# A change to a kernel

A Trainium2 kernel in raw Bass. Each change is traced through the code before it is run; then its result is given, and at the end why.

## The inputs

From the reference program:

~~~python
D_MODEL = 2048
BATCH = 1
SEQ = 512
DEPTH = 1
CHUNK = 64
Q_BLOCK = 128
D_MIX = D_MODEL
FOX_WIDTH = D_MIX // 2
GLA_WIDTH = D_MIX - FOX_WIDTH
FOX_HEAD_DIM = 128
FOX_HEADS = FOX_WIDTH // FOX_HEAD_DIM
GLA_HEADS = 4
GLA_DV = GLA_WIDTH // GLA_HEADS
GLA_DK = GLA_DV // 2
GLA_KEY_WIDTH = GLA_HEADS * GLA_DK
GLA_GATE_RANK = 16
GLA_GATE_TEMP = 16.0
D_FF = 4 * D_MODEL
N_MOD = 6
EPS = 1e-6
IN_SIZES = (FOX_WIDTH, FOX_WIDTH, FOX_WIDTH, FOX_HEADS,
            GLA_KEY_WIDTH, GLA_KEY_WIDTH, GLA_WIDTH, GLA_GATE_RANK, GLA_WIDTH)
IN_OFFSETS = tuple(int(o) for o in np.cumsum(IN_SIZES)[:-1])
D_IN_PROJ = int(sum(IN_SIZES))
kernel_name = "hymba_fox_gla_sandwich_adaln_block"
_drawn_inputs = setup_inputs
def setup_inputs(seed: int = 0) -> dict:
    key = jax.random.key(seed)
    ks = jax.random.split(key, 20)
    nrm = lambda k, shape, s: jax.random.normal(k, shape, jnp.float32) * s
    gain = lambda k, shape: 1.0 + nrm(k, shape, 0.02)
    L = DEPTH
    return {
        "x": nrm(ks[0], (BATCH, SEQ, D_MODEL), 1.0),
        "c": nrm(ks[1], (BATCH, D_MODEL), 1.0),
        "w_ada": nrm(ks[2], (L, D_MODEL, N_MOD * D_MODEL), 0.5 * D_MODEL ** -0.5),
        "b_ada": nrm(ks[3], (L, N_MOD * D_MODEL), 0.02),
        "g_pre_mix": gain(ks[4], (L, D_MODEL)),
        "g_post_mix": gain(ks[5], (L, D_MODEL)),
        "w_in": nrm(ks[6], (L, D_MODEL, D_IN_PROJ), D_MODEL ** -0.5),
        "b_fgate": 2.0 + nrm(ks[7], (L, FOX_HEADS), 0.1),
        "w_gla_a2": nrm(ks[8], (L, GLA_GATE_RANK, GLA_KEY_WIDTH), GLA_GATE_RANK ** -0.5),
        "b_gla_a2": nrm(ks[9], (L, GLA_KEY_WIDTH), 0.02),
        "g_fox_out": gain(ks[10], (L, FOX_HEADS, FOX_HEAD_DIM)),
        "g_gla_out": gain(ks[11], (L, GLA_HEADS, GLA_DV)),
        "w_out": nrm(ks[12], (L, D_MIX, D_MODEL), D_MIX ** -0.5),
        "g_pre_mlp": gain(ks[13], (L, D_MODEL)),
        "g_post_mlp": gain(ks[14], (L, D_MODEL)),
        "w_mlp_in": nrm(ks[15], (L, D_MODEL, D_FF), D_MODEL ** -0.5),
        "w_mlp_out": nrm(ks[16], (L, D_FF, D_MODEL), D_FF ** -0.5),
    }
def setup_inputs(seed=0):
    import zlib
    import numpy as np
    out = dict(_drawn_inputs(seed))
    spreads = {}
    factors = {'g_pre_mix': 6.624,
     'g_post_mix': 21.421,
     'b_fgate': 6.149,
     'b_gla_a2': 8.0,
     'g_fox_out': 200.0,
     'g_gla_out': 70.855,
     'g_pre_mlp': 84.828,
     'g_post_mlp': 106.097}
    for name, (base, spread) in spreads.items():
        noise = np.random.default_rng([zlib.crc32(name.encode()), seed]).standard_normal(out[name].shape)
        drawn = base * np.exp(spread * noise) if base else spread * noise
        out[name] = __import__('jax').numpy.asarray(drawn.astype(out[name].dtype))
    for name, factor in factors.items():
        out[name] = (out[name] * factor).astype(out[name].dtype)
    return out
~~~

## The kernel

This version passes the check below. Parts that the changes do not touch are left out, as marked.

~~~python
from contextlib import ExitStack
import numpy as np
import concourse.bass as bass
from concourse import mybir
F32 = mybir.dt.float32
F32R = mybir.dt.float32r
ALU = mybir.AluOpType
ACT = mybir.ActivationFunctionType
AX_X = mybir.AxisListType.X
P = 128
KIB = 1024
def build_block(nc, x, c, w_ada, b_ada, g_pre_mix, g_post_mix, w_in, b_fgate, w_gla_a2, b_gla_a2,
                g_fox_out, g_gla_out, w_out, g_pre_mlp, g_post_mlp, w_mlp_in, w_mlp_out, out):
    _, SEQ, D = x.shape
    KT = D // P
    TB = SEQ // P
# ... lines 17 to 72 left out
    with ExitStack() as ctx:
# ... lines 74 to 166 left out
        ident = small("ident", [P, P])
# ... lines 168 to 197 left out
        bank = [pair[b // 2][:, b % 2, :] for b in range(8)]
        BA, BB = bank[6], bank[7]
# ... lines 200 to 211 left out
        am_in = [sem(f"am_in{s}") for s in range(4)]
# ... lines 213 to 219 left out
        out_done = sem("out_done")
# ... lines 221 to 251 left out
        am_sum = sem("am_sum")
# ... lines 253 to 357 left out
            return half_at[n, 1] + 1
        B11, B21, B22, B12, NEXT = range(5)
        ROLE_OF_T = (B12, B22, B11, B21)
        raw_at = [(2, 0, 3, 1, 4)]
        for u in range(UNITS):
            q = raw_at[u]
            raw_at.append((q[NEXT], q[B22], q[B11], q[B12], q[B21]))
        def raw_of(u, p):
            if p == P6:
                return v_sum
            return v_raw[raw_at[u][{P1: B11, P3: B22, P2: B21, P7: B12, P5: B11, P4: B21}[p]]]
        raw_uses = [[(u, role) for u in range(UNITS + 1) for role in range(4) if raw_at[u][role] == s]
                    for s in range(5)]
        def raw_arrived(u, role):
            s = raw_at[u][role]
            return v_in[s], 32 * (raw_uses[s].index((u, role)) + 1)
        hid_at = [HID_SLOT[i] for i in range(7)] + [7]
        while len(hid_at) < 7 * SETS:
            hid_at.append(hid_at[len(hid_at) - 8])
        hid_uses = [[o for o in range(7, 7 * SETS) if hid_at[o] == q] for q in range(8)]
        def hid_arrived(o):
            q = hid_at[o]
            return hop_in[q], 32 * (hid_uses[q].index(o) + 1)
        def hid_part(t, q):
            if q == 7:
                return t[:, 14:16, :]
            return t[:, 0:14, :].rearrange("p (l s) n -> p l s n", l=2)[:, :, q, :]
        def blocks_of(q):
            return (FBS - 2, FBS - 1) if q == 0 else (2 * q - 2, 2 * q - 1)
        def psum_of(u, p):
            if p == P2 and u == 0:
                return Q
            return {P1: X, P2: X, P3: W, P6: Y, P5: Y, P7: Q, P4: Q}[p]
        diag = v_sum[:, 0, 0:P]
        def out_psum(cg):
            return pair[(X, W)[cg // 2]][:, cg % 2, :]
        def quarters(dc):
            return y_t1[:, :, dc, :], y_t1[:, :, 2 + dc, :], y_t2[:, :, dc, :], y_t2[:, :, 2 + dc, :]
# ... lines 396 to 401 stand in the diff
        def gates_read(block):
            return 3 * block + 1
# ... lines 404 to 409 stand in the diff
        a2_split, A2_SPLIT = fill_x_lo, 2 * len(SPLIT_UNITS) + 1
        def halves_of(i, part):
            return 3 * i + part + 1
        def tile_count(r, b):
            return r * (TILES - 1) + b + 1
        def gla_tile_count(r, b):
            return r * (GLA_TILES - 1) + (FOX_GROUPS + b + 1)
        def group_view(t):
            return t[:, 0:2 * TILES * P].rearrange("p (k n) -> p k n", k=2)
        def gla_view(t):
            return group_view(t)[:, :, 0:GLA_TILES * P]
        def whole_view(t):
            return t[:, :]
        def wide_view(t):
            return t[:, :].rearrange("p (k n) -> p k n", k=4)
        block = ctx.enter_context(nc.Block())
        @block.sync
        def _(sp):
            def slot_free(m):
                sp.wait_ge(hi_done, m - 1)
                sp.wait_ge(lo_done, m - 1)
            def load_fox(r, mm, wait=True):
                if wait:
                    slot_free(r * MM_G + mm)
                dst = group_view(w_raw[mm % 2])
                for k in range(2):
                    src = w_in_t[:, 2 * mm + k, 0:3 * FOX_WIDTH].rearrange("p (s n) -> p s n", s=3)
                    to = dst[:, k, :].rearrange("p (s n) -> p s n", s=3)
                    for part in (slice(0, 2), slice(2, 3)):
                        sp.dma_start(to[:, part, :], src[:, part, bass.ds(r * 2 * P, 2 * P)])\
                            .then_inc(w_in_s[mm % 2], 16)
            def load_gla(h, mm):
                slot_free((FOX_GROUPS + h) * MM_G + mm)
                dst = group_view(w_raw[mm % 2])
                k = slice(2 * mm, 2 * mm + 2)
                for t, col, step, width in ((GK, GK_COL, GLA_DK, GLA_DK), (GV0, GV_COL, GLA_DV, GLA_DV)):
                    sp.dma_start(dst[:, :, t * P:t * P + width],
                                 w_in_t[:, k, bass.ds(h * step + col, width)]).then_inc(w_in_s[mm % 2], 16)
# ... lines 448 to 484 left out
                    sp.dma_start(hid_part(hid_r[h], q).bitcast(F32), src).then_inc(hop_in[q], 16)
            def load_x1(role):
                t = ROLE_OF_T.index(role)
                s = raw_at[UNITS][role]
                sp.dma_start(v_raw[s][:, :, :].rearrange("p h n -> p (h n)"), x1_t[:, t, :]).then_inc(x1_in[t], 16)
            def load_ada(summed, col_a, col_b):
                for u, col in enumerate((col_a, col_b)):
                    sp.wait_ge(ada_acc[u], summed)
                    sp.dma_start(ada0[u][:, :, :], w_ada_t[:, :, bass.ds(col, P)]).then_inc(ada_in[u], 16)
            def load_f(f, i):
                sp.wait_ge(am_used, f * F_ITEMS + (F_USED + i - 1))
                for part, col in enumerate((SCALE_F, SHIFT_F)):
                    sp.dma_start(af_item[i % 2][:, :, part, :],
                                 w_ada_t[:, 2 * i:2 * i + 2, bass.ds(f * 512 + col, 512)]).then_inc(am_in[i % 2], 16)
            def load_g(h, i):
                sp.wait_ge(am_used, h * G_ITEMS + (G_USED + i - 1))
                for part in range(2):
                    k = 4 * i + 2 * part
                    sp.dma_start(ag_item[i % 2][:, 2 * part:2 * part + 2, :],
                                 w_ada_t[:, k:k + 2, bass.ds(h * 512 + GATE_M, 512)]).then_inc(am_in[i % 2], 16)
            def load_g_rows(h, dst):
                for n, (row, col) in enumerate(((b_ada, GATE_M), (g_post_mix, 0))):
                    sp.dma_start(dst[:, n, :], row[0:1, bass.ds(h * 512 + col, 512)].to_broadcast([P, 512]))\
                        .then_inc(bg_in, 16)
            def load_a2(cols):
                for row in GATE_ROWS:
                    sp.dma_start(a2h[row:row + RANK, :], w_gla_a2[0, :, cols]).then_inc(a2_in, 16)
            def load_gate(q, k, col, g_post):
                load_ada(q, k * 2 * P + col, k * 2 * P + col + P)
                sp.wait_ge(ada_col, q)
                sp.dma_start(bg_bc[:, 0, :], b_ada[0:1, bass.ds(k * 2 * P + col, 2 * P)].to_broadcast([P, 2 * P]))\
                    .then_inc(bg_in, 16)
                sp.dma_start(bg_bc[:, 1, :], g_post[0:1, bass.ds(k * 2 * P, 2 * P)].to_broadcast([P, 2 * P]))\
                    .then_inc(bg_in, 16)
            def load_am(n):
                if n >= 4:
                    sp.wait_ge(am_used, items_used(n - 3))
                block, i = divmod(n, 4)
# ... lines 523 to 530 stand in the diff
                if block == 0:
                    sp.wait_ge(wm_zero, 2)
                k = slice(4 * block, 4 * block + 4)
                sp.dma_start(wm_raw[:, k, 0:RANK], w_in_t[:, k, GA_COL:GA_COL + RANK]).then_inc(fill_in[block], 16)
                sp.dma_start(wm_raw[:, k, 32:32 + FOX_HEADS], w_in_t[:, k, FF_COL:FF_COL + FOX_HEADS])\
                    .then_inc(fill_in[block], 16)
            sp.dma_start(rows_c[:, :], c[0:1, :].rearrange("o (k p) -> (o k) p", p=P)).then_inc(c_in, 16)
            for t in range(TB):
                load_x(t)
            for block in range(S_BLOCKS):
                for n in range(4 * block, 4 * block + 4):
                    load_am(n)
                load_wm(block)
                for u in (2 * block, 2 * block + 1):
                    load_fill(u)
            load_fox(0, 0, wait=False)
            sp.dma_start(b_fg[32:40, :], b_fgate.rearrange("o h -> h o")).then_inc(bfg_in, 16)
            FOX_AFTER = {17: (1,), 23: (2,), 25: (3,), 28: (4,), 30: (5, 6), 31: (7,)}
            for n in range(16, 32):
                load_am(n)
                for mm in FOX_AFTER.get(n, ()):
                    load_fox(0, mm, wait=mm > 1)
            def load_cumb(f):
                sp.wait_ge(ev_act, 3 * f + 1)
                for n in range(2):
                    sp.dma_start(cumb[n][:, :], cum_dram[bass.ds(2 * f + n, 1), :].to_broadcast([P, SEQ]))\
                        .then_inc(cumb_in, 16)
            F_AT = {0: (0,), 1: (1,), 2: (2, 3), 4: (4,), 5: (5,), 6: (6,), 7: (7,)}
            G_AT = {0: 0, 1: 1, 4: 2, 5: 3}
            with sp.Fori(1, FOX_GROUPS) as r:
                for mm in range(MM_G):
                    load_fox(r, mm)
                    if mm == 1:
                        sp.wait_ge(cum_out, 16)
                        load_cumb(r - 1)
                    for i in F_AT.get(mm, ()):
                        load_f(r - 1, i)
                    if mm == 1:
# ... lines 569 to 633 left out
                def next_operand(i):
                    sp.wait_ge(v_used, product_end(n + i))
                    load_hidden(7 * group + 8 + i)
                if u:
                    sp.wait_ge(v_lo, product_end(n - 7 + P4))
                load_next(u + 1, B11)
                if first and group < SETS - 1:
                    if u:
                        sp.wait_ge(v_used, product_end(n - 7 + P4))
                    load_hidden(7 * group + 7)
                if last:
                    next_operand(P1)
                sp.wait_ge(v_lo, product_end(n + P3))
                sp.wait_ge(t_dve, 2 * u + 2)
                sp.wait_ge(t_pool, 2 * u + 1)
                load_next(u + 1, B21)
                if last:
                    next_operand(P3)
                    next_operand(P2)
                sp.wait_ge(v_lo, product_end(n + P7))
                load_next(u + 1, B12)
                if last:
                    next_operand(P6)
                sp.wait_ge(v_lo, product_end(n + P5))
                load_next(u + 1, B22)
                if last:
                    next_operand(P7)
                    next_operand(P5)
            def store_row(t):
                s = raw_at[UNITS][ROLE_OF_T[t]]
                sp.dma_start(out_t[:, t, :], v_raw[s][:, :, :].rearrange("p h n -> p (h n)")).then_inc(out_done, 16)
            sp.wait_ge(o_ready, 1)
            store_row(2)
            sp.wait_ge(o_row, CG)
            store_row(3)
            sp.wait_ge(o_ready, 2)
            store_row(0)
            for half in range(2):
# ... lines 672 to 678 stand in the diff
                pe.matmul(dst, a[0], b[0], start=start, stop=False, skip_group_check=onto)
                pe.matmul(dst, a[0], b[1], start=False, stop=False, skip_group_check=onto)
                return pe.matmul(dst, a[1], b[0], start=False, stop=stop, skip_group_check=onto)
            def group_steps(r, first, slot, tiles):
                for k in range(KT):
                    s, m = (k // 2) % 2, r * MM_G + k // 2
                    hi, lo = group_view(w_hi[s])[:, k % 2, :], group_view(w_lo[s])[:, k % 2, :]
                    if k % 2 == 0:
                        pe.wait_ge(hi_done, m + 1)
                        pe.wait_ge(lo_done, m + 1)
                    if first:
                        slot(2 * k)
                        pe.wait_ge(mod_lo, k + 1)
                    for b in range(tiles):
                        if k == 0 and first and b < GLA_HEADS:
                            pe.wait_ge(fill_park, b + 1)
                        elif k == 0 and not first:
                            pe.wait_ge((ev_act, ev_dve)[b % 2], r * 3 - 2 + b // 2)
                        cols = slice(b * P, b * P + P)
                        last = split_mm(bank[b][:, :], (hi[:, cols], lo[:, cols]),
                                        (in_hi[:, k, :], in_lo[:, k, :]), k == 0, k == KT - 1)
                        if k == KT - 1 and b < tiles - 1:
                            last.then_inc(tile_sum, 1)
                        if b == tiles - 1 and k % 2:
                            last.then_inc(w_used, 1)
                        if not first and b == 2:
                            slot(2 * k)
                    if not first:
                        slot(2 * k + 1)
            def query_columns():
                pe.wait_ge(gq_used, KT)
                for h in range(GLA_HEADS):
                    pe.matmul(BA[:, 8 + h:9 + h], gq_acc[:, h * P:h * P + P], ones[:, 0:1], start=True, stop=True)
            def f_columns(f):
                pe.wait_ge(am_used, f * F_ITEMS + (F_USED + F_ITEMS))
                for part in range(2):
                    for j in range(4):
                        last = pe.matmul(BA[:, 4 * part + j:4 * part + j + 1], af_acc[:, part, j * P:j * P + P],
# ... lines 717 to 727 left out
            def fox_value(f, half):
                if half == 0:
# ... lines 730 to 733 left out
                for t in range(TB):
                    last = pe.transpose((BB, BA)[half][:, t * P:t * P + P], grp[:, VA + half, t * P:t * P + P], ident[:, :])
                last.then_inc(fox_v_tr, 1)
            def fox_logit(f, j):
# ... lines 738 to 743 left out
                pe.matmul(BA[:, 0:(i + 1) * P], grp[:, q_tile, i * P:i * P + P], grp[:, k_tile, 0:(i + 1) * P],
                          start=True, stop=True).then_inc(fox_qk, 1)
            def fox_slot(s, f):
# ... lines 747 to 750 left out
                if s % 3 == 2 and 5 <= s <= 26:
# ... lines 752 to 757 left out
                    for t in range(j % TB + 1):
                        last = pe.transpose(BB[:, t * P:t * P + P], prob[:, t * P:t * P + P], ident[:, :])
                    last.then_inc(fox_p_tr, 1)
                if s % 3 == 1 and 7 <= s <= 28:
# ... lines 762 to 766 left out
                    for t in range(i + 1):
                        last = pe.matmul(BB[:, 0:P], prob_t[:, t * P:t * P + P], fv_tok[:, j // TB, t, :],
# ... lines 769 to 773 left out
            def fox_out_transpose(f, j):
                pe.wait_ge(fox_norm, 8 * f + j + 1)
                return pe.transpose(BB[:, P:2 * P], f_o[:, :], ident[:, :])
            def gla_slot(s, h, last_head=False):
                if s == 0:
# ... lines 779 to 784 left out
                    pe.matmul(BA[:, :], a2_r[:, :], ga_r[:, :], start=True, stop=True).then_inc(gla_z, 1)
                if s in (1, 3):
                    if s == 3:
                        pe.wait_ge(gla_v_tok, 2 * h + 1)
                    for t in range(TB):
                        last = pe.transpose(BB[:, t * P:t * P + P], grp[:, GV0 + s // 2, t * P:t * P + P], ident[:, :])
                    last.then_inc(gla_v_tr, 1)
                if s == 8:
                    pe.wait_ge(gla_kd, h + 1)
                    for t in range(TB):
                        last = pe.transpose(BA[:, t * P:t * P + P], g_e[:, t * P:t * P + P], ident[:, :])
                    last.then_inc(gla_k_tr, 1)
                if s in (10, 13):
                    if s == 10:
                        pe.wait_ge(gla_k_tok, h + 1)
                    else:
                        pe.wait_ge(gla_state, 2 * h + 1)
                    for n in range(4):
                        t, rows = (n + 4 * (s == 13)) // 2, slice(CHUNK * (n % 2), CHUNK * (n % 2) + CHUNK)
                        last = pe.matmul((BA, BB)[n % 2][:, (n // 2) * GLA_DV:(n // 2 + 1) * GLA_DV],
                                         kd_tok[rows, t, :], gv_tok[rows, t, :], start=True, stop=True)
                    last.then_inc(gla_u, 1)
                if s in (16, 17):
                    if s == 16:
                        pe.wait_ge(gla_state, 2 * h + 2)
                    for n in range(4):
                        ch = n + 4 * (s == 17)
                        rows = slice(CHUNK * (n % 2), CHUNK * (n % 2) + CHUNK)
                        last = pe.matmul((BA, BB)[s - 16][rows, (n // 2) * GLA_DV:(n // 2 + 1) * GLA_DV],
                                         grp[:, GQ, ch * CHUNK:ch * CHUNK + CHUNK], states[:, ch, :],
                                         start=True, stop=True)
                    last.then_inc(gla_o, 1)
                if s in (23, 24):
                    if s == 23:
                        pe.wait_ge(gla_norm, h + 1)
                    half = s - 23
                    for t in range(TB):
                        last = pe.transpose((BA, BB)[half][:, t * P:t * P + P],
                                            g_o[:, t, half * P:half * P + P], ident[:, :])
                    last.then_inc(gla_o_tr, 1)
                if s == 28 and not last_head:
                    pe.wait_ge(gla_cat, 2 * h + 1)
                    g_rows(h, BA, gg_hi)
            pe.wait_ge(consts, 1)
            pe.wait_ge(c_in, 16)
            pe.transpose(BB[:, 0:KT], rows_c[:, :], ident[0:KT, 0:KT]).then_inc(c_steps, 1)
# ... lines 831 to 836 stand in the diff
                    pe.wait_ge(rows_steps, COLS_READY)
                if k >= TILES:
                    pe.wait_ge(xt_act, k - TILES + 1)
                for t in range(TB):
                    last = pe.transpose(bank[k % TILES][:, t * P:t * P + P], x_raw[:, t, k * P:k * P + P], ident[:, :])
                last.then_inc(x_tr, 1)
            def sum_columns(block):
                pe.wait_ge(am_used, items_used(4 * block + 4))
                if block:
                    pe.wait_ge(am_col, block)
                for j in range(4):
                    col = block // S_BLOCKS * 4 + j
# ... lines 849 to 855 stand in the diff
                split = u in SPLIT_UNITS
                if split:
                    i = SPLIT_UNITS.index(u)
                    pe.wait_ge(fill_w_lo, i + 1)
                for k in (2 * u, 2 * u + 1):
                    if k in FILL_SUMS:
                        sum_columns(FILL_SUMS[k])
                    if split:
                        pe.wait_ge(fill_x_lo, 2 * i + k % 2 + 1)
                    for h in range(GLA_HEADS):
                        if split:
                            last = split_mm(bank[h][:, :], (fill_hi[i % 2][:, k % 2, h, :], fill_lo[u][:, k % 2, h, :]),
                                            (in_hi[:, k, :], in_lo[:, k, :]), k == 0, k == KT - 1)
                        else:
                            last = pe.matmul(bank[h][:, :], fill_w[u][:, k % 2, h, :], in_tmp[:, k, :],
                                             start=(k == 0), stop=(k == KT - 1))
                        if k == KT - 1:
                            last.then_inc(fill_used, 1)
                if u < MM_G - 1:
                    last.then_inc(fill_used, 1)
            for block in range(S_BLOCKS):
                pe.wait_ge(fill_in[block], 64)
                for k in range(4 * block, 4 * block + 4):
                    pe.wait_ge(fill_tmp, k + 1)
                    last = pe.matmul(BB[0:40, :], wm_raw[:, k, :], in_tmp[:, k, :], start=(k == 0), stop=(k == KT - 1))
                last.then_inc(fill_used, 1)
                fill_unit(2 * block)
                fill_unit(2 * block + 1)
            FOX_SUMS = {6: S_BLOCKS + 1, 14: S_BLOCKS + 2, 22: S_BLOCKS + 3}
            def start_slot(s):
                if s in FOX_SUMS:
                    sum_columns(FOX_SUMS[s])
                if s == 28:
                    pe.wait_ge(g_ready, 1)
                    pe.matmul(BA[0:40, 8:9], g_sum[:, :], ones[:, 0:1], start=True, stop=True).then_inc(misc_sum, 1)
            group_steps(0, True, start_slot, TILES)
            def fox_slots(f, gates=False):
                def slot(s):
# ... lines 894 to 901 left out
            def first_fox_slot(s):
                if s == 0:
                    pe.wait_ge(fz_steps, CUM_READY)
                    for t in range(TB):
                        last = pe.transpose(BA[:, t * FOX_HEADS:(t + 1) * FOX_HEADS],
                                            f_z[32:40, t * P:t * P + P], ident[32:40, 32:40])
# ... lines 908 to 918 left out
            def x1_transpose(n):
# ... lines 920 to 928 left out
                for t in range(cols.start // P, cols.stop // P):
                    last = pe.transpose(bank[4 + n % 4][:, t * P:t * P + P], y[:, t, k * P:k * P + P], ident[:, :])
# ... lines 931 to 1022 left out
            for i, (n, h) in enumerate(halves):
                u, p = n // 7, n % 7
                _, dc, group = unit_at[u]
# ... lines 1026 to 1032 left out
                if u and first and h == 0:
                    done, count = hid_arrived(o)
                    pe.wait_ge(done, count)
# ... lines 1036 to 1067 left out
            for cg in range(CG):
                pe.matmul(out_psum(cg), ident[:, :], x1_row[:, cg // 2, cg % 2 * 512:cg % 2 * 512 + 512],
# ... lines 1070 to 1074 left out
        def _(act):
# ... lines 1076 to 1094 left out
            def ada_times_c(q, half):
                if half == 0:
                    act.wait_ge(ada_in[0], 16 * (q - Q_GF + 1))
                for k in range(half * KT // 2, (half + 1) * KT // 2):
                    last = act.activation(ada0[0][:, k, :], ada0[0][:, k, :], ACT.Copy,
                                          scale=c_act[:, k:k + 1])
                if half:
# ... lines 1102 to 1110 left out
            def fox_slot(s, f):
                if s == 1:
                    act.wait_ge(fox_v_tr, 2 * f + 1)
                    act.activation(fv_tok[:, 0, :, :], BB[:, :].rearrange("p (t d) -> p t d", t=TB), ACT.Copy)\
                        .then_inc(fox_v_tok, 1)
                    act.wait_ge(fox_v_tr, 2 * f + 2)
                    act.activation(fv_tok[:, 1, :, :], BA[:, :].rearrange("p (t d) -> p t d", t=TB), ACT.Copy)\
# ... lines 1118 to 1131 left out
                if s % 3 == 0 and 6 <= s <= 27:
# ... lines 1133 to 1137 left out
                    act.activation(prob_t[:, 0:n], BB[:, 0:n], ACT.Copy).then_inc(fox_p_tok, 1)
# ... lines 1139 to 1144 left out
            def gla_slot(s, h):
# ... lines 1146 to 1148 left out
                if s in (2, 4):
                    half = s // 2 - 1
                    act.wait_ge(gla_v_tr, 2 * h + s // 2)
                    act.activation(gv_tok[:, :, half * P:half * P + P],
                                   BB[:, :].rearrange("p (t d) -> p t d", t=TB), ACT.Copy).then_inc(gla_v_tok, 1)
# ... lines 1154 to 1162 left out
                if s == 9:
                    act.wait_ge(gla_k_tr, h + 1)
                    act.activation(kd_tok[:, :, :], BA[:, :].rearrange("p (t d) -> p t d", t=TB), ACT.Copy)\
                        .then_inc(gla_k_tok, 1)
                if s in (17, 18):
                    n = s - 17
                    act.wait_ge(gla_o, 2 * h + n + 1)
                    act.activation(g_o[:, 2 * n:2 * n + 2, :],
                                   (BA, BB)[n][:, :].rearrange("p (t d) -> p t d", t=2), ACT.Copy,
# ... lines 1172 to 1186 left out
            act.activation(c_act[:, :], BB[:, 0:KT], ACT.Exp, scale=-1.0).then_inc(c_steps, 1)
            act.wait_ge(c_steps, C_ACT)
            def scale_x(t):
                act.wait_ge(x_rstd, t + 1)
                act.activation(x_raw[:, t, :], x_raw[:, t, :], ACT.Copy, scale=rstd[:, t:t + 1]).then_inc(xn_ready, 1)
            for t in range(TB):
                act.wait_ge(x_in[t], 16)
                if t:
                    act.drain()
                act.activation(x_junk[:, :], x_raw[:, t, :], ACT.Square, accum_out=ss[:, t:t + 1]).then_inc(x_ss, 1)
            for t in range(TB // 2, TB):
                scale_x(t)
            for k in range(KT):
                act.wait_ge(x_tr, k + 1)
                act.activation(xn_t[:, k, :], bank[k % TILES][:, :], ACT.Copy).then_inc(xt_act, 1)
            def fill_operand(k):
                act.wait_ge(am_col, k // 4 + 1)
                act.activation(in_tmp[:, k, :], xn_t[:, k, :], ACT.Copy, scale=mod_a[:, k:k + 1]).then_inc(fill_tmp, 1)
            def first_hi(m):
                act.wait_ge(w_in_s[m], arrived_group(0, m))
                act.wait_ge(fill_used, fill_read(4 * m + 1))
                act.activation(group_view(w_hi[m]), group_view(w_raw[m]), ACT.Copy).then_inc(hi_done, 1)
            def modulate(k):
                act.wait_ge(am_col, S_BLOCKS + k // 4 + 1)
                act.wait_ge(fill_used, fill_read(k // 2))
                act.activation(in_tmp[:, k, :], xn_t[:, k, :], ACT.Identity, scale=mod_a[:, k:k + 1],
                               bias=mod_b[:, k:k + 1]).then_inc(mod_tmp, 1)
                act.wait_ge(mod_tmp, k + 1)
                act.activation(in_hi[:, k, :], in_tmp[:, k, :], ACT.Copy).then_inc(mod_hi, 1)
            def park(h):
                act.wait_ge(fill_used, FILL_TILE + h)
                act.activation(gg[:, h * 512:h * 512 + 512], bank[h][:, :], ACT.Copy).then_inc(fill_park, 1)
            def fill_w_hi(u):
                i = SPLIT_UNITS.index(u)
                act.wait_ge(fill_in[u // 2], 64)
                if i > 1:
                    act.wait_ge(fill_used, fill_read(SPLIT_UNITS[i - 2]))
                act.activation(fill_hi[i % 2][:, :, :, :], fill_w[u][:, :, :, :], ACT.Copy).then_inc(fill_halves, 1)
            def fill_x_hi(k):
                act.wait_ge(fill_tmp, k + 1)
# ... lines 1227 to 1237 stand in the diff
            first_hi(0)
            first_hi(1)
            modulate(0)
            park(0)
            modulate(1)
            for h in range(1, GLA_HEADS):
                park(h)
            for k in range(2, KT):
                modulate(k)
                if k % 2 and k < KT - 1:
                    split_hi((k + 1) // 2, arrived_group(0, (k + 1) // 2), (k + 1) // 2 % 2, group_view)
            split_hi(MM_G, arrived_group(1, 0), 0, group_view)
            act.wait_ge(fz_steps, FZ_ABS)
            act.activation(f_a[32:40, :], f_a[32:40, :], ACT.Exp)
            act.drain()
            act.activation(f_a[32:40, :], f_a[32:40, :], ACT.Ln, bias=1.0).then_inc(fz_steps, 1)
            evict_fox(0)
            act.wait_ge(fz_steps, CUM_READY)
            act.dma_start(cum_dram, f_z[32:40, :]).then_inc(cum_out, 16)
            act.wait_ge(fz_steps, CUMQ_TR)
            act.activation(cumq[:, :, :], BA[:, 0:TB * FOX_HEADS].rearrange("p (t h) -> p t h", t=TB), ACT.Copy)\
                .then_inc(fz_steps, 1)
            act.wait_ge(fz_steps, CUMQ_READY)
            def cat_half(k):
                if k < 12:
                    act.wait_ge(w_used, (GROUPS - 1) * MM_G + k // 2 + 1)
                    if k == 0:
                        act.wait_ge(fox_out, 9 * FOX_GROUPS)
                    if k >= FOX_HEADS:
                        act.wait_ge(gla_cat, k + 1 - FOX_HEADS)
                act.activation(in_hi[:, k, :], cat[:, k, :], ACT.Copy).then_inc(cat_hi, 1)
            CAT_AT = {4 * (k // 2 + 1) + 2 + k % 2: k for k in range(12)}
            def group(r, work, view, last=False):
                for s in range(4 * MM_G):
                    work(s)
                    if last and s in CAT_AT:
                        cat_half(CAT_AT[s])
# ... lines 1275 to 1317 left out
            def square_x1(t, ready, half=None):
                cols = slice(0, D) if half is None else slice(half * D // 2, (half + 1) * D // 2)
                act.wait_ge(x1_ready, ready)
                act.activation(y[:, t, cols], x_res[:, t, cols], ACT.Square,
                               accum_out=ss_x[:, t + (half or 0):t + 1 + (half or 0)]).then_inc(x1_ss, 1)
# ... lines 1323 to 1412 left out
            def raw_ready(u, p, h):
                if p in (P1, P3, P2):
                    done, count = raw_arrived(u, {P1: B11, P3: B22, P2: B21}[p])
                    act.wait_ge(done, count)
# ... lines 1417 to 1433 left out
            def first_copy(p, quarter, done):
                act.wait_ge(v_used, product_end(p))
                act.activation(quarters(0)[quarter], pair[psum_of(0, p)][:, :, :], ACT.Copy).then_inc(done, 1)
            FIRST_COPY = {6: (P1, 0, ev_x), 7: (P3, 1, ev_w), 11: (P6, 2, ev_y), 13: (P7, 3, ev_q)}
            def square_out(k):
                t, cg, done, count = SQUARES[k]
                act.wait_ge(done, count)
# ... lines 1441 to 1448 left out
            SQUARES = []
            for dc, u in ((0, U_DC0), (1, UNITS - 1)):
                c11, c12, c22, c21 = finished(u)
                SQUARES += [(t, cg, done, count) for (done, count), cg, ts in
                            ((c11, dc, (2, 3)), (c12, 2 + dc, (2, 3)), (c22, 2 + dc, (0, 1)), (c21, dc, (0, 1)))
                            for t in ts]
            t, cg, done, count = SQUARES[-1]
            SQUARES[-1] = (t, cg, done, count + 1)
# ... lines 1457 to 1485 left out
        def _(dve):
# ... lines 1487 to 1532 left out
            def f_columns(f, gates):
                dve.wait_ge(am_sum, f + (F_COL + 1))
                if gates:
                    dve.tensor_copy(v_col[:, :], BA[:, 8:8 + GLA_HEADS])
                scale, shift = mod_a[:, bass.ds(f * 4, 4)], mod_b[:, bass.ds(f * 4, 4)]
                dve.tensor_tensor(shift, BA[:, 4:8], cols_a[:, bass.ds(f * 4 + C_SHF, 4)], ALU.add)
                dve.tensor_tensor(scale, BA[:, 0:4], cols_a[:, bass.ds(f * 4 + C_SCF, 4)], ALU.add)
                dve.drain()
                dve.tensor_tensor(scale, scale, cols_a[:, bass.ds(f * 4 + C_GPRE2, 4)], ALU.mult).then_inc(am_col, 1)
            def f_item(f, i, kk):
                dve.drain()
                if kk == 0:
                    dve.wait_ge(am_in[i % 2], f * (32 * F_ITEMS // 2) + (F_IN + 32 * (i // 2 + 1)))
# ... lines 1546 to 1559 left out
            def g_item(h, i, half):
                dve.drain()
                if half == 0:
                    dve.wait_ge(am_in[i % 2], h * (32 * G_ITEMS // 2) + (G_IN + 32 * (i // 2 + 1)))
                total = gg[:, bass.ds(h * 512, 512)]
                for kk in (2 * half, 2 * half + 1):
# ... lines 1566 to 1573 left out
                if half == 1:
# ... lines 1575 to 1595 left out
            def fox_slot(s, f, gates=False):
                if s % 3 == 0 and 3 <= s <= 24:
# ... lines 1598 to 1606 left out
                    dve.tensor_tensor_reduce(logit[:, 0:n], BA[:, 0:n], bias[:, 0:n], 1.0, MASKED,
# ... lines 1608 to 1611 left out
                if s % 3 == 1 and 7 <= s <= 28:
# ... lines 1613 to 1619 left out
                    dve.tensor_scalar(f_o[:, :], BB[:, 0:P], row_inv[:, j:j + 1], None, ALU.mult).then_inc(fox_out, 1)
# ... lines 1621 to 1640 left out
            def fox_store(f, j):
                i, head = j % TB, 2 * f + j // TB
                return dve.tensor_scalar(cat[:, bass.ds(head, 1), i * P:i * P + P].rearrange("p o n -> p (o n)"),
                                         BB[:, P:2 * P], cols_b[:, bass.ds(head + B_GFOX, 1)], None, ALU.mult)
            SIG_AT, SIG_MUL = (14, 21), 22
            def gla_slot(s, h, rows=None):
                if s == 0:
                    dve.drain()
                    dve.wait_ge(gla_z, h + 1)
                    dve.tensor_scalar(g_z[:, :], BA[:, :], cols_b[:, bass.ds(h + B_A2, 1)], None, ALU.add)
# ... lines 1651 to 1674 left out
                if s in (10, 13):
                    n0 = 4 * (s == 13)
                    dve.wait_ge(gla_u, 2 * h + 1 + (s == 13))
                    for n in range(n0, n0 + 4):
                        u = (BA, BB)[n % 2][:, (n - n0) // 2 * GLA_DV:((n - n0) // 2 + 1) * GLA_DV]
# ... lines 1680 to 1686 left out
                    last.then_inc(gla_state, 1)
                    dve.drain()
                if s == 18:
                    dve.wait_ge(gla_o_tok, 2 * h + 2)
                    for t in range(TB):
                        last = dve.tensor_tensor_reduce(g_junk[:, :], g_o[:, t, :], g_o[:, t, :], 1.0 / GLA_DV, EPS,
                                                        ALU.mult, ALU.add, ms[:, t:t + 1])
                        if t < TB - 1:
                            dve.drain()
                    last.then_inc(gla_ss, 1)
                if s == 20:
                    dve.wait_ge(gla_rstd, h + 1)
                    for t in range(TB):
                        last = dve.tensor_scalar(g_o[:, t, :], g_o[:, t, :], rstd[:, t:t + 1], None, ALU.mult)
                    last.then_inc(gla_norm, 1)
                if s in (24, 25):
                    half = s - 24
                    dve.drain()
                    dve.wait_ge(gla_o_tr, 2 * h + half + 1)
                    row = cat[:, bass.ds(h * 2 + (FOX_HEADS + half), 1), :].rearrange("p o n -> p (o n)")
                    dve.scalar_tensor_tensor(row, (BA, BB)[half][:, :], cols_b[:, bass.ds(h * 2 + (B_GGLA + half), 1)],
                                             sig[:, half, :], ALU.mult, ALU.mult).then_inc(gla_cat, 1)
                if rows and s in G_AT:
                    g_item(h, *G_AT[s])
                if rows and s == 26:
                    split_a2(h + 1)
                if rows and s == 26:
                    dve.wait_ge(gg_hi_done, h + GG_HI)
                    gate_lo(h, gg_hi)
                if rows and s == 29:
                    g_rows(h, BA, rows)
            dve.wait_ge(c_steps, C_EXP)
            dve.tensor_scalar(c_act[:, :], c_act[:, :], 1.0, None, ALU.add)
            dve.drain()
            dve.reciprocal(c_act[:, :], c_act[:, :])
            dve.drain()
            dve.tensor_tensor(c_act[:, :], c_act[:, :], BB[:, 0:KT], ALU.mult).then_inc(c_steps, 1)
            dve.drain()
# ... lines 1725 to 1735 stand in the diff
                    if i or j > 1:
                        dve.scalar_tensor_tensor(part, item, c_k, part, ALU.mult, ALU.add).then_inc(am_used, 1)
                    else:
                        dve.tensor_scalar(part, item, c_k, None, ALU.mult).then_inc(am_used, 1)
                if i == 3:
                    dve.wait_ge(am_used, items_used(n) + 4)
                    dve.tensor_tensor(total[:, :], total[:, :], am_odd[:, :], ALU.add).then_inc(am_used, 1)
            def scale_x(t):
                dve.wait_ge(x_rstd, t + 1)
                dve.tensor_scalar(x_raw[:, t, :], x_raw[:, t, :], rstd[:, t:t + 1], None, ALU.mult).then_inc(xn_ready, 1)
            scale_x(0)
            dve.wait_ge(rows_steps, ROWS_TR)
            dve.tensor_copy(cols_a[:, :], bank[5][:, 0:6 * KT])
            dve.tensor_copy(cols_b[:, :], bank[5][:, 128:148])
            dve.drain()
            for col in (C_SCM, C_SCF):
                last = dve.tensor_scalar(cols_a[:, col:col + KT], cols_a[:, col:col + KT], 1.0, None, ALU.add)
            last.then_inc(rows_steps, 1)
            def modulated_lo(k):
                dve.wait_ge(mod_hi, k + 1)
                dve.tensor_tensor(in_lo[:, k, :], in_tmp[:, k, :], in_hi[:, k, :].bitcast(F32),
                                  ALU.subtract).then_inc(mod_lo, 1)
            def fill_weights_lo(u):
                i = SPLIT_UNITS.index(u)
                dve.wait_ge(fill_halves, halves_of(i, 0))
                dve.tensor_tensor(fill_lo[u][:, :, :, :], fill_w[u][:, :, :, :], fill_hi[i % 2][:, :, :, :].bitcast(F32),
                                  ALU.subtract).then_inc(fill_w_lo, 1)
            def fill_pair_lo(u):
                i = SPLIT_UNITS.index(u)
                dve.wait_ge(fill_used, gates_read(u // 2))
                for j in range(2):
                    k = 2 * u + j
                    dve.wait_ge(fill_halves, halves_of(i, 1 + j))
                    dve.tensor_tensor(in_lo[:, k, :], in_tmp[:, k, :], in_hi[:, k, :].bitcast(F32),
                                      ALU.subtract).then_inc(fill_x_lo, 1)
            def first_lo(m):
                dve.wait_ge(hi_done, m + 1)
                dve.wait_ge(fill_used, fill_read(4 * m + 3))
                dve.tensor_tensor(group_view(w_lo[m]), group_view(w_raw[m]), group_view(w_hi[m]).bitcast(F32),
                                  ALU.subtract).then_inc(lo_done, 1)
            def mod_columns(block):
# ... lines 1777 to 1781 left out
                if block < S_BLOCKS:
                    dve.tensor_tensor(mod_a[:, k], BA[:, 0:4], col(C_SCM), ALU.add)
                    dve.drain()
                    dve.tensor_tensor(mod_a[:, k], mod_a[:, k], col(C_GPRE), ALU.mult).then_inc(am_col, 1)
                else:
                    dve.tensor_tensor(mod_b[:, k], BA[:, 4:8], col(C_SHM), ALU.add).then_inc(am_col, 1)
# ... lines 1788 to 1853 left out
            dve.tensor_tensor(g_col[:, :], BA[0:40, 8:9], b_fg[:, :], ALU.add)
            dve.drain()
            dve.tensor_scalar(f_z[32:40, :], BB[32:40, :], g_col[32:40, 0:1], None, ALU.add)
# ... lines 1857 to 1860 left out
            for row in (GATE_ROWS[0], GATE_ROWS[2]):
                dve.tensor_scalar(ga_r[row:row + RANK, :], BB[0:RANK, :], g_col[0:RANK, 0:1], None, ALU.add)
            dve.drain()
            dve.scalar_tensor_tensor(ga_r[GATE_ROWS[1]:GATE_ROWS[1] + RANK, :], BB[0:RANK, :], g_col[0:RANK, 0:1],
# ... lines 1865 to 2047 left out
            def b12_sums(u, third):
                q = raw_at[u]
                if third:
                    done, count = raw_arrived(u, B22)
                    dve.wait_ge(done, count)
# ... lines 2053 to 2055 left out
                else:
                    done, count = raw_arrived(u, B12)
                    dve.wait_ge(done, count)
# ... lines 2059 to 2061 left out
            def seam_b12(h, third=False):
# ... lines 2063 to 2066 left out
                if h == 0:
                    done, count = raw_arrived(0, B12)
                    dve.wait_ge(done, count)
                    dve.wait_ge(v_lo, product_end(P1))
                return dve.tensor_tensor(b11, b11, b12, ALU.subtract)
            def seam_sum(h):
                q = raw_at[0]
                done, count = raw_arrived(0, B22)
                dve.wait_ge(done, count)
# ... lines 2076 to 2179 left out
            dve.tensor_scalar(diag, ident[:, :], rstd[:, 3:4], None, ALU.mult).then_inc(o_diag, 1)
# ... lines 2181 to 2191 left out
        def _(pool):
# ... lines 2193 to 2202 left out
            pool.memset(ident[:, :], 0.0)
            pool.memset(ones[:, :], 1.0)
            pool.drain()
            pool.affine_select(out=ident[:, :], in_=ident[:, :], compare_op=ALU.not_equal, fill=1.0,
# ... lines 2207 to 2257 left out
            def b22_sums(u):
# ... lines 2259 to 2261 left out
                done, count = raw_arrived(u, B22)
                pool.wait_ge(done, count)
# ... lines 2264 to 2310 left out
~~~

## The check

Each version is built for the chip and then run in the instruction-level simulator with its race detector on. The run must end, and the outputs must be finite and agree with the reference within bounds. A version can fail by a data race, a semaphore race, a deadlock, NaN or inf, wrong values, a read of memory that it has not written, or a refusal by the build. The simulator fills memory that was never written with NaN and refuses most reads of bytes that still belong to an earlier tile.

## Change 1, to the kernel above

~~~diff
--- before.py
+++ after.py
@@ -396,6 +396,7 @@
         PIECES = [(slice(h * HALF, (h + 1) * HALF), k) for h in range(2) for k in range(KT // 2)]
         PIECES += [(slice(0, SEQ), k) for k in range(KT // 2, KT)]
         N_PIECES, SECOND, N_SECOND = len(PIECES), KT // 2, KT
+        WARM_X, WARM_SUM, WARM_FILL = 38, 10, 13
         def items_used(n):
             return AM_BLOCK * (n // 4) + 4 * (n % 4)
         SPLIT_UNITS = (1, 3, 5, 7)
@@ -404,6 +405,7 @@
         def fill_read(u):
             return gates_read(u // 2) + 1 + u % 2 if u < MM_G - 1 else FILL_TILE + GLA_HEADS - 1
         FILL_TILE = gates_read(S_BLOCKS - 1) + 2
+        am_tail, OUT_DONE = out_done, 16 + 16 * (TB + 1)
         gg_hi_done, GG_HI = fill_halves, 3 * len(SPLIT_UNITS) + 1
         gg_lo_done, GG_LO = fill_w_lo, len(SPLIT_UNITS) + 1
         ada_split, ADA_SPLIT = fill_x_lo, 2 * len(SPLIT_UNITS) + GLA_HEADS
@@ -523,8 +525,9 @@
                 col = (SCALE_M, SHIFT_M)[block // S_BLOCKS] + block % S_BLOCKS * 512
                 for half in range(2):
                     k = 4 * i + 2 * half
+                    done = am_tail if n == 3 and half else am_in[n % 4]
                     sp.dma_start(am_item[n % 4][:, 2 * half:2 * half + 2, :], w_ada_t[:, k:k + 2, col:col + 512])\
-                        .then_inc(am_in[n % 4], 16)
+                        .then_inc(done, 16)
             def load_x(t):
                 sp.dma_start(x_raw[:, t, :], x_t[:, t, :]).then_inc(x_in[t], 16)
             def load_wm(block):
@@ -672,7 +675,7 @@
                 sp.wait_ge(o_ready, 3 + half)
                 sp.dma_start(out_t[:, 1, half * D // 2:(half + 1) * D // 2], v_raw[raw_at[UNITS][ROLE_OF_T[1]]][:, half, :])\
                     .then_inc(out_done, 16)
-            sp.wait_ge(out_done, 16 * (TB + 1))
+            sp.wait_ge(out_done, OUT_DONE)
         @block.tensor
         def _(pe):
             def split_mm(dst, a, b, start, stop, onto=False):
@@ -831,6 +834,10 @@
             pe.wait_ge(rows_in, 16 * 9)
             pe.transpose(bank[5][:, 0:6 * KT], rows_a[:, :], ident[0:6 * KT, 0:6 * KT])
             pe.transpose(bank[5][:, 128:148], rows_b[:, :], ident[0:20, 0:20]).then_inc(rows_steps, 1)
+            def keep_clock(n, unread):
+                for _ in range(n):
+                    pe.transpose(unread[:, 0:P], ident[:, :], ident[:, :])
+            keep_clock(WARM_X, BA)
             for k in range(KT):
                 if k == 0:
                     pe.wait_ge(xn_ready, TB)
@@ -849,7 +856,9 @@
                     last = pe.matmul(BA[:, col:col + 1], am_acc[block % 3][:, j * P:j * P + P], ones[:, 0:1],
                                      start=True, stop=True)
                 last.then_inc(am_sum, 1)
+            keep_clock(WARM_SUM, BA)
             sum_columns(0)
+            keep_clock(WARM_FILL, BB)
             pe.wait_ge(xt_act, KT)
             FILL_SUMS = {3: 1, 7: 2, 11: 3, 14: S_BLOCKS}
             def fill_unit(u):
@@ -1227,11 +1236,12 @@
                 act.activation(in_hi[:, k, :], in_tmp[:, k, :], ACT.Copy).then_inc(fill_halves, 1)
             for block in range(S_BLOCKS):
                 units = [u for u in SPLIT_UNITS if u // 2 == block]
-                fill_w_hi(units[0])
+                if block:
+                    fill_w_hi(units[0])
                 for k in range(4 * block, 4 * block + 4):
                     fill_operand(k)
                 for u in units:
-                    if u != units[0]:
+                    if block == 0 or u != units[0]:
                         fill_w_hi(u)
                     fill_x_hi(2 * u)
                     fill_x_hi(2 * u + 1)
@@ -1725,11 +1735,13 @@
             def add_am(n):
                 block, i = divmod(n, 4)
                 total = am_acc[block % 3]
-                dve.wait_ge(am_in[n % 4], 32 * (n // 4 + 1))
+                dve.wait_ge(am_in[n % 4], 32 * (n // 4 + 1) - (16 if n % 4 == 3 else 0))
                 if i == 0 and block >= 3:
                     dve.wait_ge(am_sum, block - 2)
                 for j in range(4):
                     part = (total, am_odd)[j % 2][:, :]
+                    if n == 3 and j == 2:
+                        dve.wait_ge(am_tail, 16)
                     item, c_k = am_item[n % 4][:, j, :], c_act[:, 4 * i + j:4 * i + j + 1]
                     if i or j > 1 or (j and block):
                         dve.wait_ge(am_used, items_used(n) + j - 1)
~~~

### Trace

1. The hunks, in order.
- H1: constants `WARM_X, WARM_SUM, WARM_FILL = 38, 10, 13`.
- H2: `am_tail` is a second name for semaphore `out_done`; `OUT_DONE = 16 + 16 * (TB + 1)`.
- H3: the second DMA of `load_am(3)` increments `am_tail` in place of `am_in[3]`.
- H4: the last SP wait on `out_done` uses `OUT_DONE`.
- H5: `keep_clock`; 38 PE transposes of `ident` into `BA[:, 0:128]` (bank 6) before the x transposes.
- H6: 10 transposes into `BA[:, 0:128]` before `sum_columns(0)`, 13 into `BB[:, 0:128]` (bank 7) after it.
- H7: on ACT, `fill_w_hi(1)` moves behind `fill_operand(0..3)` for block 0.
- H8: DVE `add_am` waits 16 less on `am_in[3]`, and waits `am_tail >= 16` at n = 3, j = 2.

2. `am_in[3]` counts (H3, H8). The slot is loaded at n = 3, 7, ..., 31. Increments: n = 3 gives 16 (half 0 only), every later n gives 32. Totals: 16, 48, 80, ..., 240. Waits: n = 3: 32 - 16 = 16; n = 7: 64 - 16 = 48; n = 15: 128 - 16 = 112, and 16 + 3 * 32 = 112; n = 31: 256 - 16 = 240. All match. Can the DMAs of n = 7 fill the wait of n = 3? `load_am(7)` waits `am_used >= items_used(4)`, which is `AM_BLOCK`, reached only when DVE has finished `add_am(3)`. `load_f` and `load_g` use `am_in[i % 2]`, so `F_IN` and `G_IN` concern slots 0 and 1 alone. The counts hold.

3. Reads of `am_item[3]` at n = 3. j = 0, 1 read rows 0:2, written by half 0, covered by `am_in[3] >= 16`. j = 2 reads row 2 after `dve.wait_ge(am_tail, 16)`, and j = 3 follows that wait on the same queue. Can a store meet this wait instead? The first `store_row(2)` stands behind `sp.wait_ge(o_ready, 1)`, and on the SP queue behind `load_am(7)`, whose `am_used` wait needs DVE to be past the `am_tail` wait. So 16 means that one DMA in full, which is the condition the Trainium skill, "DMA: Bandwidth & Descriptors", sets for data having landed.

4. Final count (H2, H4). With TB = 512 / 128 = 4, `OUT_DONE` = 16 + 80 = 96. Increments: one tail DMA, `store_row(2)`, `(3)`, `(0)` and two halves make 6 * 16 = 96. The wait is the full total and is reachable.

5. ACT order (H7). With `SPLIT_UNITS = (1, 3, 5, 7)`, block 0 has `units = [1]`. New order: `fill_operand(0..3)`, `fill_w_hi(1)`, `fill_x_hi(2)`, `fill_x_hi(3)`. `fill_operand` increments `fill_tmp`, not `fill_halves`, so `fill_halves` still goes 1, 2, 3 as `halves_of(0, 0..2)` expects. Block 1 calls `fill_w_hi(3)` once, first; the later condition `block == 0 or u != units[0]` is false. Block 3 does the same with unit 7. Is there a cycle? `fill_operand(0)` waits `am_col >= 1` from DVE `mod_columns(0)`. If DVE ran `fill_weights_lo(1)` before that, it would wait on `fill_halves >= 1`, now behind `am_col`. The DVE call order stands in lines 1788 to 1853, left out; this point stays open. `fill_operand` reads `xn_t` and `mod_a`, neither covered by the `fill_in[0]` wait that moved.

6. Operand legality (H5, H6). `pe.transpose(unread[:, 0:P], ident, ident)` reads SBUF and writes 128 columns to one PSUM bank, the path TensorE has. `ident` is written by Pool; PE passes `pe.wait_ge(consts, 1)` before its first transpose. The dtype of `ident` and the line that increments `consts` are left out.

7. `keep_clock(WARM_X, BA)`. Who touches bank 6 earlier? The printed PE writes before it go to `BB` and `bank[5]`. The first DVE read of `BA` is in `mod_columns(0)`, which needs the result of `sum_columns(0)`. The x transposes write `bank[k % TILES]`. `TILES` is left out, but `load_fox` fills 3 * 256 columns per k, 6 tiles of 128, and `tile_count` uses `TILES - 1` beside three evictions per engine, so `TILES` = 6 and banks 0 to 5 are used. Bank 6 has no reader at this time. The neighbour `bank[5]` transposes keep their own increment. The Trainium skill, "TensorE: Matmul & The Clock Gate", states that matmuls start and end in program order, so the repeated writes on PE are ordered among themselves.

8. `keep_clock(WARM_SUM, BA)`. It follows the 16 x transposes and precedes `sum_columns(0)`. ACT is reading banks 0 to 5 at this time, not bank 6. `sum_columns(0)` then writes `BA[:, 0:4]` with `start=True`, overwriting the identity there, and DVE reads `BA[:, 0:4]` after `am_sum`. Later users of columns 4:8 and 8:9 also write with `start=True`. The leftover identity reaches no result.

9. `keep_clock(WARM_FILL, BB)`: who reads bank 7 before it? PE writes `BB[:, 0:KT]` with the transpose of `rows_c`. ACT reads it in the `Exp` into `c_act`, and DVE reads it in `dve.tensor_tensor(c_act, c_act, BB[:, 0:KT], ALU.mult).then_inc(c_steps, 1)`. The 13 transposes overwrite columns 0:128. Is the overwrite ordered after both reads? PE passes `pe.wait_ge(am_used, items_used(4))` in `sum_columns(0)`. `am_used` is incremented by DVE `add_am` instructions, which come after the `dve.drain()` that follows the `c_act` product. So the DVE read is complete. The ACT read is complete before DVE passes `dve.wait_ge(c_steps, C_EXP)`. Both reads precede the overwrite through that chain.

10. Readers and writers of `BB` after it. While the 13 transposes run, DVE reads `BA[:, 0:4]` in `mod_columns(0)`: bank 6 against bank 7. The Trainium skill, "PSUM — Partial Sum Buffer", gives the collision per bank and quadrant, and different banks run clean. The two banks are halves of `pair[3]`, at `b % 2` = 0 and 1. Next, `pe.matmul(BB[0:40, :], ..., start=(k == 0))` at k = 0 clears the written-bits of bank 7 on partitions 0 to 63 and overwrites 0:40 over all columns; k = 1 to 15 add. No `keep_clock` call falls inside this group, since all three stand before the block loop. DVE reads `BB[32:40, :]` and `BB[0:RANK, :]`, both inside the rows rewritten. The gate sums are unchanged.

11. Waits on PE. No wait is removed, and `keep_clock` has none, so no cycle is added. `pe.wait_ge(xt_act, KT)` still precedes the fill matmuls into banks 0 to 3. No buffer is added.

12. Weighing. The semaphore totals match (steps 2 to 4), the reuse of `out_done` is ordered through `am_used`, and the warm-up writes land in banks without a reader at the time. The riskiest new access is the overwrite of `BB[:, 0:128]` over the `c` column read by DVE; it is closed by `pe.wait_ge(am_used, items_used(4 * block + 4))` with the `dve.drain()` after the `c_act` product. The DVE order of step 5 is unseen and the printed lines show no cycle. The version is expected to pass.

Verdict before the run: it passes the check (chance of passing: 82 in 100).

### Result

The version passed the check. It also gave the right result on a Trainium2 chip.

## Why change 1 passed

A near version failed with a data race:

~~~text
PsumBankConflict: PSUM bank conflict (core 0): DVE READ(pair3) and the earlier PE WRITE(pair3) both use PSUM bank 6, partitions 0-31, and nothing orders them: the earlier instruction is PE instruction #132 and engine DVE is only synchronized with PE instructions through #119.
Prior Instruction I-2012 :  PE Matmult out=[dt.float32@pair3_set+128:[[1024, 128], [1, 128]]] in=[dt.float32@ident_158_set:[[128, 128], [1, 128]], dt.float32@ident_158_set:[[128, 128], [1, 128]]] start_tensor_calc=True stop_tensor_calc=True is_transpose=True tile_size=(128, 128) tile_position=(0, 0) 
[cut]
~~~

From that version to this one:

~~~diff
--- before.py
+++ after.py
@@ -835,8 +835,8 @@
             pe.transpose(bank[5][:, 0:6 * KT], rows_a[:, :], ident[0:6 * KT, 0:6 * KT])
             pe.transpose(bank[5][:, 128:148], rows_b[:, :], ident[0:20, 0:20]).then_inc(rows_steps, 1)
-            def keep_clock(n):
+            def keep_clock(n, unread):
                 for _ in range(n):
-                    pe.transpose(BA[:, P:2 * P], ident[:, :], ident[:, :])
-            keep_clock(WARM_X)
+                    pe.transpose(unread[:, 0:P], ident[:, :], ident[:, :])
+            keep_clock(WARM_X, BA)
             for k in range(KT):
                 if k == 0:
@@ -857,7 +857,7 @@
                                      start=True, stop=True)
                 last.then_inc(am_sum, 1)
-            keep_clock(WARM_SUM)
+            keep_clock(WARM_SUM, BA)
             sum_columns(0)
-            keep_clock(WARM_FILL)
+            keep_clock(WARM_FILL, BB)
             pe.wait_ge(xt_act, KT)
             FILL_SUMS = {3: 1, 7: 2, 11: 3, 14: S_BLOCKS}
~~~

The weak spot is the bank that the last warm-up writes. `sum_columns(0)` ends with `last.then_inc(am_sum, 1)`, and DVE then reads `BA[:, 0:4]` while PE runs 13 more transposes that no semaphore covers. `keep_clock(WARM_FILL, BB)` sends them to bank 7, so they stay off bank 6.

The near version wrote every warm-up to `BA[:, P:2 * P]`. The message's `pair3_set+128` in bank 6 is that slice. The PE count fits: 1 + 2 + 38 + 64 + 10 + 4 = 119 is the last matmul of `sum_columns(0)`, and 119 + 13 = 132 is the last warm-up transpose. The DVE read is likely the one in `mod_columns(0)`; the message is cut before naming it.

The rule stands in the message and in the Trainium skill, "PSUM — Partial Sum Buffer": two engines on one bank and quadrant collide even at disjoint columns. Columns 128:256 against 0:4 therefore gave no protection. The near version on a chip: not run.

The two calls into `BA` are safe because they precede `sum_columns(0)` on PE, so its increment covers them. `BB` is free because `pe.wait_ge(am_used, items_used(4 * block + 4))` follows DVE's read of `BB[:, 0:KT]` and its `dve.drain()`. The kernel before the change had no warm-up writes.

The trace in hindsight. Step 10 decided it: the 13 transposes use bank 7 while DVE reads bank 6, which keeps apart the two accesses that the near version most likely put on bank 6 together. Step 9 closed the earlier reads of `BB`. Step 12 ranked that overwrite as the riskiest access; the near run points to the bank choice of step 10.

Step 8 is false in "the 16 x transposes": there are `KT` × `TB` = 16 × 4 = 64.

Step 7 inferred `TILES` = 6 and the first DVE read of `BA`, because the lines that settle them are left out. Steps 2, 6 and 9 rested on unprinted `AM_BLOCK`, `consts` and `C_EXP` lines. The pass settles step 5's open doubt: no cycle through `fill_halves` and `am_col`.

To carry over. When filler PE instructions are added after a semaphore increment, check the PSUM bank they write against every ACT or DVE access which that increment releases. Unused columns of the same bank and quadrant are not a safe target.
